# A change to a kernel

A Trainium2 kernel in raw Bass. Each change is traced through the code before it is run; then its result is given, and at the end why.

## The inputs

From the reference program:

~~~python
D_MODEL = 1024
BATCH = 1
SEQ = 256
DEPTH = 2
N_EVEN = (DEPTH + 1) // 2
N_ODD = DEPTH // 2
DIFF_HEADS = 4
DIFF_QK_DIM = 64
DIFF_V_DIM = 2 * DIFF_QK_DIM
ATTN_Q_BLOCK = 128
MOBA_HEADS = 4
MOBA_HEAD_DIM = 128
MOBA_BLOCK = 256
MOBA_TOPK = 3
MOBA_Q_CHUNK = 64
DIFF_QK_W = DIFF_HEADS * 2 * DIFF_QK_DIM
DIFF_V_W = DIFF_HEADS * DIFF_V_DIM
MOBA_W = MOBA_HEADS * MOBA_HEAD_DIM
HY_IN_W = 2 * DIFF_QK_W + DIFF_V_W + 3 * MOBA_W
HY_MIX_W = DIFF_V_W + MOBA_W
GLA_HEADS = 4
GLA_K_W = D_MODEL // 2
GLA_V_W = D_MODEL
GLA_DK = GLA_K_W // GLA_HEADS
GLA_DV = GLA_V_W // GLA_HEADS
GLA_GATE_RANK = 16
GLA_GATE_NORM = 16.0
GLA_CHUNK = 64
GLA_IN_W = 2 * GLA_K_W + 2 * GLA_V_W + GLA_GATE_RANK
D_FF = 4 * D_MODEL
ROPE_THETA = 10000.0
LN_EPS = 1e-5
RMS_EPS = 1e-5
DEEPNORM_ALPHA = (2 * DEPTH) ** 0.25
DEEPNORM_BETA = (8 * DEPTH) ** -0.25
N_MIXERS = 2
N_ATTN_LAYERS = (DEPTH + 1) // 2
N_POOL_LAYERS = DEPTH // 2
GRID_W = 64
EPS = 1e-6
HEAD_DIM = 64
N_KV_HEADS = 4
def setup_inputs(seed=0):
    out = dict(first_inputs(seed))
    for name, value in second_inputs(seed + 1).items():
        if name != "x":
            out[name + "_2"] = value
    return out
def setup_inputs(seed=0):
    import zlib
    import numpy as np
    out = dict(_drawn_inputs(seed))
    spreads = {}
    factors = {'diff_subln': 8.0,
     'gla_b_gate': 8.0,
     'gla_norm': 8.0,
     'attn_norm_2': 3.687,
     'attn_q_gain_2': 8.0,
     'attn_k_gain_2': 7.687,
     'xattn_norm_2': 7.551,
     'mem_norm_2': 5.282,
     'ffn_conv_b_2': 2.941}
    for name, (base, spread) in spreads.items():
        noise = np.random.default_rng([zlib.crc32(name.encode()), seed]).standard_normal(out[name].shape)
        drawn = base * np.exp(spread * noise) if base else spread * noise
        out[name] = jnp.asarray(drawn.astype(out[name].dtype))
    for name, factor in factors.items():
        out[name] = (out[name] * factor).astype(out[name].dtype)
    return out
~~~

## The kernel

This version passes the check below. Parts that the changes do not touch are left out, as marked.

~~~python
from contextlib import ExitStack
import numpy as np
import concourse.bass as bass
from concourse import mybir
from concourse.alu_op_type import AluOpType as ALU
ACT = mybir.ActivationFunctionType
AX = mybir.AxisListType.X
F32 = mybir.dt.float32
F32R = mybir.dt.float32r
BF16 = mybir.dt.bfloat16
U8 = mybir.dt.uint8
P = 128
D = 1024
T = 256
TT = T // P
KT = D // P
D_FF = 4096
D_FF2 = 2816
DEPTH = 2
ALPHA = (2 * DEPTH) ** 0.25
EPS_LN = 1e-5
# ... lines 22 to 25 left out
SLAB = 2048
RING = 4
RAWS = 2
LOOKAHEAD = 3
CH = 512
GLA_COLS = 3088
SQ_GROUPS = D_FF // 256
# ... lines 33 to 39 left out
C_TRI = C_MASK + P
C_ROPE_D = C_TRI + P
C_ROPE_M = C_ROPE_D + 4 * 64
C_ROPE_X = C_ROPE_M + 4 * 128
# ... lines 44 to 50 stand in the diff
XA_P, XA_PT, XA_K, XA_V = 0, 1024, 5632, 7680
PO_M, PO_W = 0, 2048
A_ALL = 9728
class Stage:
    slabs = frees = readies = 0
    def __init__(self, n, evacs, readies=0):
        self.s0, self.f0, self.r0 = Stage.slabs, Stage.frees, Stage.readies
# ... lines 58 to 60 left out
def plan():
    Stage.slabs = Stage.frees = Stage.readies = 0
    st = {}
    st["hy_in"] = Stage(12, 12, 6)
    st["hy_out"] = Stage(4, 0, 2)
    st["ffn0"] = Stage(2 * SQ_GROUPS, SQ_GROUPS)
    st["gla"] = Stage(13, 5 + 8, 4)
    st["gla_out"] = Stage(4, 0, 2)
    st["ffn1"] = Stage(2 * SQ_GROUPS, SQ_GROUPS)
# ... lines 70 to 78 left out
NORMS = ["hy_heads", "ln_mix0", "ln_ffn0", "gla_heads", "ln_mix1", "mem0", "ln_ffn1", "attn", "qk_k", "qk_q0", "qk_q1",
         "xattn0", "ffn0", "mem1", "pool", "xattn1", "ffn1", "final"]
PREPS = ["hy_in", "hy_out", "ffn0", "gla", "gla_out", "ffn1", "mem0", "qkv", "wo", "xq0", "xo0", "conv0", "mem1", "xq1", "xo1", "conv1"]
XNS = ["hy_heads", "gla_heads", "attn", "qk_heads", "xattn0", "x_heads0", "ffn0", "pool", "xattn1", "x_heads1", "ffn1", "final"]
XS = ["mix0", "ffn0", "mix1", "ffn1", "wo", "xo0", "conv0", "pool", "xo1", "conv1"]
QKV_COLS = [D, 0, CH]
# ... lines 85 to 89 left out
def norm_count(name, t=TT - 1):
    return 2 * NORMS.index(name) + t + 1
def at(i, step, k):
    return k if i is None else i * step + k
def build(nc, d):
    st, S = plan()
    out = d["out"]
    with ExitStack() as ctx:
        def sb(name, shape, dt=F32):
            return ctx.enter_context(nc.sbuf_tensor(name, shape, dt))
        def sem(name):
            return ctx.enter_context(nc.semaphore(name))
        raw = sb("raw", [P, RAWS, SLAB])
        wh = sb("wh", [P, RING, SLAB], F32R)
        wl = sb("wl", [P, RING, SLAB], F32R)
        xh = sb("xh", [P, KT, T], F32R)
        xl = sb("xl", [P, KT, T], F32R)
        hh = sb("hh", [P, 2, 2, T], F32R)
        hl = sb("hl", [P, 2, 2, T], F32R)
        X = sb("X", [P, TT, D])
        xn = sb("xn", [P, TT, D])
        arena = sb("arena", [P, A_ALL])
        qk = sb("qk", [P, 16, T])
        gains = sb("gains", [P, 4, D])
        con = sb("con", [P, C_ALL])
        lvmask = sb("lvmask", [P, 8 * P], U8)
        zero_bf = sb("zero_bf", [P, CH], BF16)
        bfc = sb("bfc", [P, 2 * P], BF16)
        lam = sb("lam", [P, 4])
        subln = sb("subln", [P, P])
        qkg = sb("qkg", [P, 2, 64])
        ropeg = sb("ropeg", [P, 4, TT, 64])
        glag = sb("glag", [P, T])
        cw = sb("cw", [P, 2, 4, 2 * FT2])
        var = sb("var", [P, TT, 20])
        rstd = sb("rstd", [P, TT, 20])
# ... lines 126 to 131 stand in the diff
        rr = sb("rr", [P, TT, 24])
        qsc = sb("qsc", [P, TT, 2, 16])
        one_row = sb("one_row", [1, P])
        ps = [ctx.enter_context(nc.psum_tensor(f"ps{i}", [P, CH], F32)) for i in range(8)]
# ... lines 136 to 143 left out
        def ar(col, *dims):
            n = int(np.prod(dims))
            v = arena[:, col:col + n]
            if len(dims) == 2:
                v = v.rearrange("p (a b) -> p a b", b=dims[1])
            elif len(dims) == 3:
                v = v.rearrange("p (a b c) -> p a b c", b=dims[1], c=dims[2])
            return v
        xflat = xn[:, :, :].rearrange("p t d -> p (t d)")
# ... lines 153 to 157 left out
        kd = xn[:, 0, :].rearrange("p (t n) -> p t n", t=TT)
# ... lines 159 to 165 left out
        def bank2(b):
            return ps[b][:, :].rearrange("p (a t) -> p a t", t=T)
        def bank4(b):
            return ps[b][:, :].rearrange("p (a t) -> p a t", t=P)
# ... lines 170 to 173 left out
        def slab_dn(buf, slot):
            return buf[:, slot, :].rearrange("p (k n) -> p k n", n=D)
# ... lines 176 to 180 left out
        slab_used = sem("slab_used")
# ... lines 182 to 191 left out
        cw_done = sem("cw_done")
        gain_loaded = [sem(f"gain_loaded{i}") for i in range(4)]
        pool_init = sem("pool_init")
        pool_order = sem("pool_order")
# ... lines 196 to 201 stand in the diff
        lam_sum = sem("lam_sum")
        lam_exp = sem("lam_exp")
        rope_done = sem("rope_done")
        blk_T = sem("blk_T")
# ... lines 206 to 221 left out
        hid_lo = sem("hid_lo")
# ... lines 223 to 225 left out
        ff_first = sem("ff_first")
# ... lines 227 to 286 left out
        def _(sp):
# ... lines 288 to 300 left out
            def ffn(s0, w1, w2):
# ... lines 302 to 323 left out
            sp.dma_start(X[:, :, :], d["x"][0].rearrange("(t p) d -> p t d", p=P)).then_inc(x_loaded, 16)
# ... lines 325 to 353 left out
            for t in range(TT):
                sp.wait_ge(xn_ready, xn_count("final", t))
                sp.dma_start(out[0, t * P:(t + 1) * P, :], xn[:, t, :]).then_inc(out_done, 16)
            sp.wait_ge(out_done, 16 * TT)
        @block.gpsimd
        def _(pool):
            def gain(k):
                nc.gpsimd.dma_start(gains[:, k % 4, :], d[GAINS[k]].partition_broadcast(P))\
                    .then_inc(gain_loaded[k % 4], 16)
# ... lines 363 to 365 left out
            def step(ins):
                order[0] += 1
                ins.then_inc(pool_order, 1)
                pool.wait_ge(pool_order, order[0])
            def norm(name, nh, scale, eps, ln=False, col=0):
                for t in range(TT):
                    pool.wait_ge(var_ready, norm_count(name, t))
                    dst = rstd[:, t, col:col + nh]
                    src = mv[:, t, 1:2] if ln else var[:, t, col:col + nh]
                    step(nc.gpsimd.tensor_scalar(dst, src, scale, eps, ALU.mult, ALU.add))
                    nc.gpsimd.tensor_tensor(dst, dst, mhalf[:, 0:nh], ALU.pow).then_inc(rstd_ready, 1)
# ... lines 377 to 398 left out
            for k in range(4):
                gain(k)
            pool.wait_ge(pool_init, 3)
            norm("hy_heads", 4, 1.0 / 128, EPS_RMS1)
            norm("ln_mix0", 1, 1.0, EPS_LN, ln=True)
            pool.wait_ge(x_ready, x_count("mix0"))
            gain(4), gain(5)
            step(nc.gpsimd.memset(wup, 0.0))
# ... lines 407 to 413 stand in the diff
            for lv in range(1, len(LEVELS) + 2):
                s = (LEVELS + [P])[lv - 1]
                b2, e2 = two(ar(GL_B, 4, T), s), two(gE[:, lv % 2], s)
                mid = b2[:, :, 0, s - 1:s].to_broadcast([P, 4 * T // (2 * s), s])
# ... lines 418 to 423 left out
            norm("gla_heads", 4, 1.0 / 256, EPS_RMS1)
            pool.wait_ge(xn_ready, xn_count("gla_heads"))
            key_zeros("gqa", range(0, 8, 2))
            load_mem()
            norm("ln_mix1", 1, 1.0, EPS_LN, ln=True)
            pool.wait_ge(x_ready, x_count("mix1"))
            gain(8), gain(9)
# ... lines 431 to 437 stand in the diff
            pool.wait_ge(xn_ready, xn_count("attn"))
            gain(13)
            for name, (h0, nh) in zip(("qk_k", "qk_q0", "qk_q1"), QK_HEADS):
                norm(name, nh, 1.0 / 64, EPS_RMS2, col=h0)
            norm("xattn0", 1, 1.0 / D, EPS_RMS2)
            pool.wait_ge(xn_ready, xn_count("xattn0"))
            gain(14)
            pool.wait_ge(xn_ready, xn_count("x_heads0"))
            load_mem()
            norm("ffn0", 1, 1.0 / D, EPS_RMS2)
            pool.wait_ge(xn_ready, xn_count("ffn0"))
            gain(15)
            norm("mem1", 1, 1.0 / D, EPS_RMS2)
            pool.wait_ge(mem_normed, 2 * TT)
            gain(16)
            pool.wait_ge(hid_lo, 2 * SQ_GROUPS + CV_GROUPS)
            nc.gpsimd.dma_start(ar(PO_M, TT, 4 * T), d["c_pool"].rearrange("(t p) n -> p t n", p=P)).then_inc(pool_loaded, 16)
            nc.gpsimd.dma_start(ar(PO_W, 8, T), d["pool_w"].rearrange("g (k p) n -> p (g k) n", p=P)).then_inc(pool_loaded, 16)
            norm("pool", 1, 1.0 / D, EPS_RMS2)
            pool.wait_ge(xn_ready, xn_count("pool"))
            gain(17)
            for name in ("xattn1", "ffn1", "final"):
                norm(name, 1, 1.0 / D, EPS_RMS2)
        @block.scalar
        def _(act):
            order = [0]
            def step(ins):
                order[0] += 1
                ins.then_inc(act_order, 1)
                act.wait_ge(act_order, order[0])
            def split(s, i=None, dstep=0):
# ... lines 469 to 471 left out
                if s >= RING:
                    act.wait_ge(slab_used, at(i, dstep, s - RING + 1))
                nc.scalar.activation(wh[:, s % RING, :], raw[:, s % RAWS, :], ACT.Copy).then_inc(wh_ready, 1)
            def prep(name, base=0, ts=range(TT)):
                for t in ts:
# ... lines 477 to 480 left out
            def copy_a(stage, k, dst, i=None, nstep=0, base=0):
                s = stage.s0 + k[1]
                act.wait_ge(bank_ready, at(i, nstep, stage.r0 + k[0] + 1))
                nc.scalar.activation(dst(0), ps[base + 2 * (k[0] % 2)][:, :], ACT.Copy).then_inc(bank_free, 1)
                act.wait_ge(slab_used, at(i, 2 * nstep, s + 2))
                nc.scalar.activation(dst(1), ps[base + 2 * (k[0] % 2) + 1][:, :], ACT.Copy).then_inc(bank_free, 1)
            def copy_b(stage, j, dst, scale=1.0, base=0):
                act.wait_ge(slab_used, stage.s0 + j + 1)
                nc.scalar.activation(dst, bank2(base + j % 4), ACT.Copy, scale=scale).then_inc(bank_free, 1)
            def splits(stage, a, b):
                for j in range(a, b):
                    split(stage.s0 + j + LOOKAHEAD)
            def rms_stats(src, w, v, ts=range(TT)):
# ... lines 494 to 499 stand in the diff
                for f in range(0, len(fills), 2):
                    kind, n = fills[f]
                    act.wait_ge(blk_T, base + f + 1)
                    if kind:
                        for a in range(2):
                            kp = key_pairs(kind, n + a * (2 if kind == "gqa" else 1))
                            for u in range(2):
                                hs = slice(64 * u, 64 * u + 64)
# ... lines 508 to 511 left out
            def softmax(pairs, q0):
                def copy_pT(q):
# ... lines 514 to 520 left out
                    nc.scalar.activation(ar(HY_PT, 2, CH)[:, q % 2, 0:w], ps[ring(kind) + q % 2][:, 0:w], ACT.Copy).then_inc(wT_copied, 1)
                for q, (kind, t, j) in enumerate(pairs, q0):
# ... lines 523 to 528 left out
                    for u in range(2):
                        ins = nc.scalar.activation(ar(pa, 2, 2, T)[:, q % 2, u, 0:w], bank2((q - q0) % ring(kind))[:, u, 0:w], ACT.Exp,
                                                   bias=nb[:, t, c + u:c + u + 1],
                                                   scale=qsc[:, t, 0, c + u:c + u + 1] if kind == "gqa" else SCALE[kind],
                                                   accum_out=rs[:, t, c + u:c + u + 1])
# ... lines 534 to 536 left out
            def ffn(name, base):
                stage = st[name]
                s0 = stage.s0
                r, h = ar(SQ_R, 2, CH), ar(SQ_H, 2, CH)
                def group(g, i=None):
                    up = s0 + 2 * g - 1 if g else s0
                    act.wait_ge(slab_used, at(i, 4, up + 1))
                    nc.scalar.activation(r[:, g % 2, :], ps[g % 2][:, :], ACT.Relu).then_inc(bank_free, 1)
                    act.wait_ge(hid_sq, at(i, 2, base + g + 1))
                    nc.scalar.activation(hh[:, g % 2, :, :].rearrange("p k t -> p (k t)"), h[:, g % 2, :], ACT.Copy).then_inc(hid_hi, 1)
                split(s0 + LOOKAHEAD)
                group(0)
                with act.Fori(0, (SQ_GROUPS - 2) // 2) as i:
                    for g in (1, 2):
                        split(s0 + 2 * g - 1 + LOOKAHEAD, i, 4)
# ... lines 552 to 560 stand in the diff
                cg, cv, sg, h = ar(CV_G, 2, 2, T), ar(CV_V, 2, 2, T), ar(CV_S, 2, CH), ar(CV_H, 2, CH)
                def mid(bank, dst, ft, i):
                    for a in range(2):
                        f = at(i, 8, ft + a)
                        ins = nc.scalar.activation(dst[:, a, :], bank2(bank)[:, a, :], ACT.Identity,
                                                   scale=cw[:, l, 1, bass.ds(f, 1)], bias=cw[:, l, 3, bass.ds(f, 1)])
                    ins.then_inc(conv_mid, 1)
                def group(g, i=None):
# ... lines 569 to 571 left out
                    act.wait_ge(slab_used, at(i, 12, up + 1))
# ... lines 573 to 576 left out
                    act.wait_ge(slab_used, at(i, 12, up + 2))
# ... lines 578 to 581 left out
                    nc.scalar.activation(hh[:, g % 2, :, :].rearrange("p k t -> p (k t)"), h[:, g % 2, :], ACT.Copy).then_inc(hid_hi, 1)
# ... lines 583 to 602 left out
            nc.scalar.activation(cw[:, :, :, :].rearrange("p l a j -> p (l a j)"), ps[7][:, 0:16 * FT2], ACT.Copy).then_inc(cw_done, 1)
# ... lines 604 to 608 left out
            for t in range(TT):
                act.wait_ge(pv_done, Q_HY + 6 * t + 4)
                nc.scalar.activation(ar(HY_SQ, TT, CH)[:, t, :], ps[out_bank("diff", t, 0)][:, :], ACT.Square).then_inc(sq_done, 1)
            prep("hy_out")
            splits(st["hy_out"], 1, 3)
# ... lines 614 to 620 stand in the diff
            nc.scalar.activation(hlow, bank2(2)[:, 1, :], ACT.Copy).then_inc(bank_free, 1)
            def qk_copy(j):
                splits(g, 1 + j, 2 + j)
                act.wait_ge(slab_used, g.s0 + 2 + j)
# ... lines 625 to 627 left out
            for t in range(TT):
                act.wait_ge(z_ready, t + 1)
                step(nc.scalar.activation(gTmp[:, t, :], ps[4 + t][:, :], ACT.Abs))
                step(nc.scalar.activation(gTmp[:, t, :], gTmp[:, t, :], ACT.Exp, scale=-1.0))
                nc.scalar.activation(gTmp[:, t, :], gTmp[:, t, :], ACT.Ln, bias=1.0).then_inc(ln_done, 1)
# ... lines 633 to 654 left out
            for t in range(TT):
                rv = ar(A_NAT, TT, 2048)[:, t, D:2 * D]
# ... lines 657 to 661 left out
            for t in range(TT):
                act.wait_ge(go_ready, t + 1)
                for hp in range(2):
                    ins = nc.scalar.activation(xn[:, t, hp * CH:(hp + 1) * CH], ps[t + 2 * hp][:, :], ACT.Square)
# ... lines 666 to 668 left out
            prep("ffn1")
            splits(st["gla_out"], 3, 4)
            rms_stats(mem, mem_loaded, lambda t: 16)
            ffn("ffn1", SQ_GROUPS)
            def splits_stats(stage, x):
                rms_stats(X, x_ready, x_at(x), (0,))
                splits(stage, 1, 3)
                rms_stats(X, x_ready, x_at(x), (1,))
            def keys(l, j):
                copy_b(st[f"mem{l}"], j, xk[:, 2 * j:2 * j + 2, :])
            def mem_values(l, c, base):
# ... lines 680 to 685 stand in the diff
                keys(0, j)
                splits(g, j + 1, j + 2)
            splits(g, 5, 6)
            mem_values(0, 0, 0)
# ... lines 690 to 694 left out
            for c, (h0, nh) in enumerate(QK_HEADS):
                splits(g, 2 * c, 2 * c + 2)
                copy_a(g, (c, 2 * c), lambda t: nat[:, t, QKV_COLS[c]:QKV_COLS[c] + CH], base=4)
                for t in range(TT):
                    e = 2 * c + t
                    act.wait_ge(bank_free, g.f0 + 4 + e + 1)
                    if e >= 2:
                        act.wait_ge(var_ready, norm_count("qk_k", 0) + e - 2)
                    nc.scalar.activation(ar(QK_SQ, 2, CH)[:, e % 2, 0:64 * nh], nat[:, t, 64 * h0:64 * (h0 + nh)], ACT.Square).then_inc(sq_done, 1)
# ... lines 704 to 708 left out
            for l in range(2):
# ... lines 710 to 724 left out
                conv(f"conv{l}", l, 2 * SQ_GROUPS + CV_GROUPS * l, 0)
# ... lines 726 to 745 left out
        def _(dve):
            order = [0]
            def step(ins):
                order[0] += 1
                ins.then_inc(dve_order, 1)
            def sync():
                dve.wait_ge(dve_order, order[0])
            def split(s, i=None, dstep=0):
# ... lines 754 to 756 left out
                nc.vector.tensor_tensor(wl[:, s % RING, :], raw[:, s % RAWS, :], wh[:, s % RING, :].bitcast(F32), ALU.subtract)\
                    .then_inc(wl_ready, 1)
            def splits(stage, a, b):
                for j in range(a, b):
                    split(stage.s0 + j + LOOKAHEAD)
            def prep(name, base=0, ts=range(TT)):
                for t in ts:
                    for half in range(2):
                        dve.wait_ge(xh_done, 4 * PREPS.index(name) + 2 * t + half + 1)
                        part = slice(4 * half, 4 * half + 4), slice(t * P, (t + 1) * P)
                        nc.vector.tensor_tensor(xl[:, part[0], part[1]], bank4(base + t + 2 * half), xh[:, part[0], part[1]].bitcast(F32),
                                                ALU.subtract).then_inc(bank_free, 1)
            def gain(name):
                k = GK[name]
                dve.wait_ge(gain_loaded[k % 4], 16 * (k // 4 + 1))
                return gains[:, k % 4, :]
            def ln_part(c, t, wait_ct, base=0):
                cs = slice(c * CH, (c + 1) * CH)
                wait_ct(c, t)
                step(nc.vector.scalar_tensor_tensor(X[:, t, cs], X[:, t, cs], ALPHA, ps[base + 2 * c + t][:, :], ALU.mult, ALU.add))
                sync()
                step(nc.vector.bn_stats(bst[:, t, c, :], X[:, t, cs]))
                if c == 1:
                    sync()
                    nc.vector.bn_aggr(mv[:, t, :], bst[:, t, :, :].rearrange("p c s -> p (c s)")).then_inc(var_ready, 1)
            def ln_center(kind, l, t):
                gg = gain(f"ln_{kind}_g{l}")
                dve.wait_ge(var_ready, norm_count(f"ln_{kind}{l}", t))
                step(nc.vector.scalar_tensor_tensor(X[:, t, :], X[:, t, :], mv[:, t, 0:1], gg, ALU.subtract, ALU.mult))
            def ln_scale(kind, l, t):
                bb = gain(f"ln_{kind}_b{l}")
                sync()
                dve.wait_ge(rstd_ready, norm_count(f"ln_{kind}{l}", t))
                nc.vector.scalar_tensor_tensor(X[:, t, :], X[:, t, :], rstd[:, t, 0:1], bb, ALU.mult, ALU.add).then_inc(x_ready, 1)
            def ln_mix(l, stage):
                w = wait_a(stage)
                ln_part(0, 0, w), ln_part(1, 0, w)
                ln_center("mix", l, 0), ln_scale("mix", l, 0)
                splits(stage, 1, 2)
                ln_part(0, 1, w)
                splits(stage, 2, 3)
                ln_part(1, 1, w)
# ... lines 799 to 811 stand in the diff
                        dve.wait_ge(bank_ready, stage.r0 + c + 1)
                    else:
                        dve.wait_ge(slab_used, stage.s0 + 2 * c + 2)
                return w
            def wait_ffn(s_end, f):
                def w(c, t):
                    if t == 0:
                        dve.wait_ge(ff_first, f + 1)
                    else:
                        dve.wait_ge(slab_used, s_end)
                return w
            def residual(c, t, wait_ct, base=0):
                cs = slice(c * CH, (c + 1) * CH)
                wait_ct(c, t)
                ins = nc.vector.tensor_tensor(X[:, t, cs], ps[base + 2 * c + t][:, :], X[:, t, cs], ALU.add)
                if c == 1:
                    ins.then_inc(x_ready, 1)
            def residual_rms(stage, name, gain_name):
# ... lines 830 to 832 left out
                rms_apply(name, gain_name, ts=(0,))
# ... lines 834 to 836 left out
                rms_apply(name, gain_name, ts=(1,))
            def rms_apply(name, gain_name, src=X, dst=xn, done=xn_ready, ts=range(TT)):
                gg = gain(gain_name)
                for t in ts:
                    dve.wait_ge(rstd_ready, norm_count(name, t))
                    nc.vector.scalar_tensor_tensor(dst[:, t, :], src[:, t, :], rstd[:, t, 0:1], gg, ALU.mult, ALU.mult).then_inc(done, 1)
            def blocks(base, fills, bank=4):
                for f in range(1, len(fills), 2):
                    kind, n = fills[f]
                    dve.wait_ge(blk_T, base + f + 1)
                    if kind:
                        for a in range(2):
                            kp = key_pairs(kind, n + a * (2 if kind == "gqa" else 1))
                            for u in range(2):
                                hs = slice(64 * u, 64 * u + 64)
# ... lines 852 to 855 left out
            def softmax(pairs, q0, after):
                def post(q):
                    kind, t, j = pairs[q - q0]
                    w = width(kind, t)
                    if kind == "diff":
# ... lines 861 to 867 left out
                        nc.vector.scalar_tensor_tensor(p[:, 0, 0:w], p[:, 0, 0:w], rr[:, t, c:c + 1], p[:, 1, 0:w],
                                                       ALU.mult, ALU.subtract).then_inc(diff_w, 1)
                    else:
# ... lines 871 to 873 left out
                        nc.vector.tensor_copy(ar(pbuf(kind)[1], 2, CH)[:, q % 2, 0:2 * w], ps[ring(kind) + q % 2][:, 0:2 * w]).then_inc(pT_copied, 1)
                for q, (kind, t, j) in enumerate(pairs, q0):
# ... lines 876 to 880 left out
                    if kind == "gqa":
                        ins = nc.vector.tensor_tensor(nb[:, t, c:c + 2], mx[:, t, c:c + 2], qsc[:, t, 1, c:c + 2], ALU.mult)
                    else:
                        ins = nc.vector.tensor_scalar(nb[:, t, c:c + 2], mx[:, t, c:c + 2], -SCALE[kind], None, ALU.mult)
# ... lines 885 to 892 left out
            def heads_out(dst, src, col, n, w, t):
                return nc.vector.tensor_tensor(dst.rearrange("p (h w) -> p h w", w=w), src.rearrange("p (h w) -> p h w", w=w),
                                               rr[:, t, col:col + n].unsqueeze(2).to_broadcast([P, n, w]), ALU.mult)
            def rope(x, tmp, g, half, cos, sin):
                xg = x.rearrange("p (g a h) -> p g a h", a=2, h=half)
                tg = tmp.rearrange("p (g a h) -> p g a h", a=2, h=half)
                for a in range(2):
                    tab = sin[:, a * half:(a + 1) * half].unsqueeze(1).to_broadcast([P, g, half])
                    step(nc.vector.tensor_tensor(tg[:, :, a, :], xg[:, :, 1 - a, :], tab, ALU.mult))
                sync()
                xw = x.rearrange("p (g w) -> p g w", w=2 * half)
                step(nc.vector.tensor_tensor(xw, xw, cos.unsqueeze(1).to_broadcast([P, g, 2 * half]), ALU.mult))
                sync()
                return nc.vector.tensor_tensor(x, x, tmp, ALU.add)
            def ffn(name, base):
                stage = st[name]
                s0 = stage.s0
                r, h = ar(SQ_R, 2, CH), ar(SQ_H, 2, CH)
                def group(g, i=None):
                    dve.wait_ge(bank_free, at(i, 2, stage.f0 + 4 + g + 1))
                    nc.vector.tensor_tensor(h[:, g % 2, :], r[:, g % 2, :], r[:, g % 2, :], ALU.mult).then_inc(hid_sq, 1)
                    dve.wait_ge(hid_hi, at(i, 2, base + g + 1))
                    nc.vector.tensor_tensor(hl[:, g % 2, :, :].rearrange("p k t -> p (k t)"), h[:, g % 2, :],
                                            hh[:, g % 2, :, :].rearrange("p k t -> p (k t)").bitcast(F32), ALU.subtract).then_inc(hid_lo, 1)
                split(s0 + LOOKAHEAD)
                group(0)
                with dve.Fori(0, (SQ_GROUPS - 2) // 2) as i:
                    for g in (1, 2):
                        split(s0 + 2 * g - 1 + LOOKAHEAD, i, 4)
# ... lines 922 to 930 stand in the diff
                cg, cv, sg, h = ar(CV_G, 2, 2, T), ar(CV_V, 2, 2, T), ar(CV_S, 2, CH), ar(CV_H, 2, CH)
                def taps(bank, dst, ft, e, i):
                    dve.wait_ge(conv_mid, at(i, 8, cbase + e + 1))
                    for a in range(2):
                        ins = nc.vector.scalar_tensor_tensor(dst[:, a, 1:T], bank2(bank)[:, a, 0:T - 1], cw[:, l, 0, bass.ds(at(i, 8, ft + a), 1)],
                                                             dst[:, a, 1:T], ALU.mult, ALU.add)
                    ins.then_inc(conv_tap, 1)
                    dve.wait_ge(conv_tap, at(i, 8, cbase + e + 1))
                    for a in range(2):
                        ins = nc.vector.scalar_tensor_tensor(dst[:, a, 0:T - 1], bank2(bank)[:, a, 1:T], cw[:, l, 2, bass.ds(at(i, 8, ft + a), 1)],
                                                             dst[:, a, 0:T - 1], ALU.mult, ALU.add)
                    ins.then_inc(bank_free, 1)
                def group(g, i=None):
# ... lines 944 to 951 left out
                    nc.vector.tensor_tensor(h[:, g % 2, :], sg[:, g % 2, :], cv[:, g % 2].rearrange("p a t -> p (a t)"), ALU.mult).then_inc(hid_sq, 1)
# ... lines 953 to 955 left out
                    nc.vector.tensor_tensor(hl[:, g % 2, :, :].rearrange("p k t -> p (k t)"), h[:, g % 2, :],
                                            hh[:, g % 2, :, :].rearrange("p k t -> p (k t)").bitcast(F32), ALU.subtract).then_inc(hid_lo, 1)
# ... lines 958 to 976 left out
            nc.vector.tensor_reduce(lam[:, 2:4], pairs4[:, :, 0, :], AX, ALU.add).then_inc(lam_sum, 1)
# ... lines 978 to 995 left out
            for t in range(TT):
                rope(nat[:, t, 0:1024], xn[:, 0, :], 16, 32, rope_d[0][:, t, :], rope_d[1][:, t, :]).then_inc(rope_done, 1)
# ... lines 998 to 1000 left out
            for t in range(TT):
                rope(nat[:, t, 1024:2048], xn[:, 0, :], 8, 64, rope_m[0][:, t, :], rope_m[1][:, t, :]).then_inc(rope_done, 1)
# ... lines 1003 to 1007 left out
            step(nc.vector.tensor_scalar(lam[:, 2:3], lam[:, 2:3], LAMBDA_INIT, None, ALU.add))
            blocks(0, HY_FILLS)
            def moba_out(t):
# ... lines 1011 to 1013 left out
                return heads_out(xn[:, t, CH:D], ps[out_bank("moba", t, 0)][:, :], 8, 4, P, t)
            softmax(HY_PAIRS, Q_HY, lambda k: moba_out(0).then_inc(moba_free, 1) if k == 5 else None)
            for t in range(TT):
                dve.wait_ge(sq_done, t + 1)
                nc.vector.tensor_reduce(var[:, t, 0:4], ar(HY_SQ, TT, CH)[:, t, :].rearrange("p (h w) -> p h w", w=P), AX, ALU.add)\
                    .then_inc(var_ready, 1)
            for t in range(TT):
                if t:
                    moba_out(t)
                dve.wait_ge(rstd_ready, t + 1)
                dst = xn[:, t, 0:CH].rearrange("p (h w) -> p h w", w=P)
                step(nc.vector.tensor_tensor(dst, bank4(out_bank("diff", t, 0)), rstd[:, t, 0:4].unsqueeze(2).to_broadcast([P, 4, P]), ALU.mult))
                sync()
                nc.vector.tensor_tensor(dst, dst, subln[:, :].unsqueeze(1).to_broadcast([P, 4, P]), ALU.mult).then_inc(xn_ready, 1)
                prep("hy_out", ts=(t,))
                if t == 0:
                    splits(st["hy_out"], 0, 1)
            ln_mix(0, st["hy_out"])
            prep("ffn0")
            splits(st["hy_out"], 3, 4)
# ... lines 1034 to 1039 stand in the diff
            for t in range(TT):
                dve.wait_ge(ln_done, t + 1)
                nc.vector.scalar_tensor_tensor(gg[:, t, :], ps[4 + t][:, :], 0.0, gTmp[:, t, :], ALU.min, ALU.subtract).then_inc(g_ready, 1)
            splits(g, 2, 5)
            att = ar(GL_ATT, TT, 4, P)
            dve.wait_ge(pool_init, 4)
            def decayed(lv):
# ... lines 1047 to 1052 left out
                nc.vector.tensor_tensor(z2[:, :, 0, :], k2[:, :, 0, :], e2[:, :, 0, :], ALU.mult)
                nc.vector.tensor_tensor(z2[:, :, 1, :], q2[:, :, 1, :], e2[:, :, 1, :], ALU.mult).then_inc(zlev_ready, 1)
# ... lines 1055 to 1067 left out
            for t in range(TT):
                rv = ar(A_NAT, TT, 2048)[:, t, D:2 * D].rearrange("p (h w) -> p h w", w=T)
                dve.wait_ge(r_act, t + 1)
                nc.vector.tensor_tensor(rv, rv, glag[:, :].unsqueeze(1).to_broadcast([P, 4, T]), ALU.mult).then_inc(sr_done, 1)
            splits(st["gla_out"], 0, 1)
            for t in range(TT):
                dve.wait_ge(sq_done, TT + t + 1)
                nc.vector.tensor_reduce(var[:, t, 0:4], xn[:, t, :].rearrange("p (h w) -> p h w", w=T), AX, ALU.add).then_inc(var_ready, 1)
            for t in range(TT):
                dve.wait_ge(rstd_ready, norm_count("gla_heads", t))
                for hp in range(2):
                    step(nc.vector.tensor_tensor(xn[:, t, hp * CH:(hp + 1) * CH].rearrange("p (h w) -> p h w", w=T), bank2(t + 2 * hp),
                                                 rstd[:, t, 2 * hp:2 * hp + 2].unsqueeze(2).to_broadcast([P, 2, T]), ALU.mult))
                sync()
                dve.wait_ge(sr_done, t + 1)
                nc.vector.tensor_tensor(xn[:, t, :], xn[:, t, :], ar(A_NAT, TT, 2048)[:, t, D:2 * D], ALU.mult).then_inc(xn_ready, 1)
                prep("gla_out", ts=(t,))
            ln_mix(1, st["gla_out"])
            prep("ffn1")
            splits(st["gla_out"], 3, 4)
            rms_apply("mem0", "mem_norm0", mem, mem, mem_normed)
# ... lines 1089 to 1096 stand in the diff
            g = st["qkv"]
            nat = ar(A_NAT, TT, 1536)
            def head_sums(c, t):
                h0, nh = QK_HEADS[c]
                dve.wait_ge(sq_done, 2 * TT + 2 * c + t + 1)
                nc.vector.tensor_reduce(var[:, t, h0:h0 + nh], ar(QK_SQ, 2, CH)[:, t, 0:64 * nh].rearrange("p (h w) -> p h w", w=64),
                                        AX, ALU.add).then_inc(var_ready, 1)
            def axial(c, t):
# ... lines 1105 to 1111 left out
                for b in range(2):
                    step(nc.vector.tensor_tensor(t5[:, :, :, b, :], x5[:, :, :, 1 - b, :],
                                                 s5[:, :, b, :].unsqueeze(1).to_broadcast([P, nh, 2, 16]), ALU.mult))
# ... lines 1115 to 1117 left out
                step(nc.vector.tensor_tensor(x3, x3, ropeg[:, k, t, :].unsqueeze(1).to_broadcast([P, nh, 64]), ALU.mult))
# ... lines 1119 to 1123 left out
            for t in range(TT):
                x3 = nat[:, t, D:D + 256].rearrange("p (h w) -> p h w", w=64)
                dve.wait_ge(rstd_ready, norm_count("qk_k", t))
                step(nc.vector.tensor_tensor(x3, x3, rstd[:, t, 16:20].unsqueeze(2).to_broadcast([P, 4, 64]), ALU.mult))
# ... lines 1128 to 1130 left out
                for u in range(2):
                    ins = nc.vector.tensor_tensor(kdt[:, :, u, :], x.rearrange("p (g w) -> p g w", w=64),
                                                  tmp.rearrange("p (g w) -> p g w", w=64), ALU.add)
                ins.then_inc(rope_done, 1)
            for c in (1, 2):
                splits(g, 2 * c, 2 * c + 2)
                for t in range(TT):
# ... lines 1138 to 1140 left out
                    nc.vector.tensor_tensor(x, x, tmp, ALU.add).then_inc(rope_done, 1)
# ... lines 1142 to 1144 left out
            for t in range(TT):
                dve.wait_ge(rstd_ready, norm_count("qk_q1", t))
# ... lines 1147 to 1149 left out
            def qk_heads(t):
# ... lines 1151 to 1154 left out
                heads_out(xn[:, t, CH:D], ps[out_bank("gqa", t, 4)][:, :], 8, 8, 64, t).then_inc(xn_ready, 1)
# ... lines 1156 to 1161 left out
            for l in range(2):
# ... lines 1163 to 1193 left out
                if l == 0:
# ... lines 1195 to 1199 left out
                    for t in range(TT):
                        for c in range(2):
                            cs = slice(c * CH, (c + 1) * CH)
# ... lines 1203 to 1206 left out
                        ins.then_inc(x_ready, 1)
# ... lines 1208 to 1212 left out
        def _(pe):
            def slab(s, i=None, step=0):
                pe.wait_ge(wl_ready, at(i, step, s + 1))
# ... lines 1216 to 1228 left out
            def chunk_a(stage, c, j, i=None, cstep=0, free=None, base=0, between=None):
                for half in range(2):
                    s = stage.s0 + j + half
                    slab(s, i, 2 * cstep)
                    wa, wb = slab_a(wh, s % RING), slab_a(wl, s % RING)
                    for t in range(TT):
# ... lines 1235 to 1239 left out
                        ts = slice(t * P, (t + 1) * P)
                        for k in range(4):
# ... lines 1242 to 1244 left out
                            ins = nc.tensor.matmul(o, xl[:, kt, ts], wa[:, k, :], start=False, stop=(kt == KT - 1))
                        if half == 1 and t == 0:
                            ins.then_inc(bank_ready, 1)
                    ins.then_inc(slab_used, 1)
                    if between:
                        between(half)
            def project_out(stage, src, w, v):
                for t in range(TT):
                    ts = slice(t * P, (t + 1) * P)
                    prep(src, w, v, ts=(t,))
                    for c in range(2):
                        for half in range(2):
                            s = stage.s0 + 2 * c + half
                            slab(s)
                            if c == 0:
                                pe.wait_ge(bank_free, stage.f0 + 2 * t + half + 1)
                            wa, wb = slab_a(wh, s % RING), slab_a(wl, s % RING)
                            o = ps[2 * c + t][:, :]
                            for k in range(4):
                                kt = 4 * half + k
                                nc.tensor.matmul(o, xh[:, kt, ts], wa[:, k, :], start=(kt == 0), stop=False)
                                nc.tensor.matmul(o, xh[:, kt, ts], wb[:, k, :], start=False, stop=False)
                                ins = nc.tensor.matmul(o, xl[:, kt, ts], wa[:, k, :], start=False, stop=(kt == KT - 1))
                            if t == 1:
                                ins.then_inc(slab_used, 1)
                        if t == 0:
                            ins.then_inc(bank_ready, 1)
            def slab_up(s, bank, tiles=(0, 1), i=None, step=0, stage=None):
                slab(s, i, step)
                wa, wb = slab_b(wh, s % RING), slab_b(wl, s % RING)
                for a in tiles:
                    o = bank2(bank)[:, a, :]
                    cs = slice(a * P, (a + 1) * P)
                    for kt in range(KT):
                        if stage and a == tiles[0] and kt % 4 == 0:
                            pe.wait_ge(bank_free, stage.f0 + 3 + kt // 4)
                        nc.tensor.matmul(o, wa[:, kt, cs], xh[:, kt, :], start=(kt == 0), stop=False)
                        nc.tensor.matmul(o, wa[:, kt, cs], xl[:, kt, :], start=False, stop=False)
                        ins = nc.tensor.matmul(o, wb[:, kt, cs], xh[:, kt, :], start=False, stop=(kt == KT - 1))
                ins.then_inc(slab_used, 1)
# ... lines 1285 to 1302 stand in the diff
            def ffn(name, base):
                stage = st[name]
                s0 = stage.s0
# ... lines 1306 to 1314 stand in the diff
                    for g in (1, 2):
# ... lines 1316 to 1323 stand in the diff
                def up(g, i=None):
                    s = s0 + 3 * g - 1 if g else s0
                    for a in range(2):
                        pe.wait_ge(bank_free, at(i, 8, stage.f0 + 2 * g + a + 1))
                        slab_up(s + a, 2 * (g % 2) + a, i=i, step=12, stage=None if g or a else stage)
                def down(g, i=None, last=False):
                    pe.wait_ge(hid_lo, at(i, 4, base + g + 1))
                    slab_down(s0 + 3 * g + 4 if not last else s0 + 3 * g + 2, g % 2, i, 12, last)
# ... lines 1332 to 1334 left out
                with pe.Fori(0, n) as i:
                    for g in range(1, 5):
                        up(g, i)
                        down(g - 1, i)
                for g in range(1 + 4 * n, CV_GROUPS):
                    up(g)
                    down(g - 1)
                down(CV_GROUPS - 1, last=True)
# ... lines 1343 to 1356 left out
            def scores(q, bank, kind, t, j):
# ... lines 1358 to 1360 left out
                ts = slice(t * P, (t + 1) * P)
# ... lines 1362 to 1467 left out
            for t in range(TT):
                nc.tensor.matmul(ps[4 + t][:, :], one_row[:, :], bgate, start=True, stop=False)
                nc.tensor.matmul(ps[4 + t][:, :], hlow[:, t * P:(t + 1) * P], wup, start=False, stop=True).then_inc(z_ready, 1)
# ... lines 1471 to 1478 left out
            def level(lv):
# ... lines 1480 to 1487 left out
                for t in range(1 if lv == 8 else TT):
                    ts = slice(t * P, (t + 1) * P)
# ... lines 1490 to 1541 left out
            for l in range(2):
# ... lines 1543 to 1550 left out
                if l == 0:
# ... lines 1552 to 1556 left out
                    for ct in range(KT):
                        for t in range(TT):
                            lo, hi = (0, P + POOL_REACH) if t == 0 else (P - POOL_REACH, T)
                            ins = nc.tensor.matmul(bank2(4 + ct // 2)[:, ct % 2, lo:hi], xn[:, t, ct * P:(ct + 1) * P],
                                                   M[:, t, (ct // 2) * T + lo:(ct // 2) * T + hi], start=(t == 0), stop=(t == 1),
                                                   skip_group_check=True)
# ... lines 1563 to 1637 left out
~~~

## The check

Each version is built for the chip and then run in the instruction-level simulator with its race detector on. The run must end, and the outputs must be finite and agree with the reference within bounds. A version can fail by a data race, a semaphore race, a deadlock, NaN or inf, wrong values, a read of memory that it has not written, or a refusal by the build. The simulator fills memory that was never written with NaN and refuses most reads of bytes that still belong to an earlier tile.

## Change 1, to the kernel above

~~~diff
--- before.py
+++ after.py
@@ -44,7 +44,7 @@
 C_ALL = C_ROPE_X + 4 * 64
 A_NAT = 0
 HY_P, HY_PT, HY_SQ = 6144, 7168, 8192
-SQ_R, SQ_H = 0, 1024
+SQ_R, SQ_H, SQ_JUNK = 0, 1024, 2048
 CV_G, CV_V, CV_S, CV_H = 0, 1024, 2048, 3072
 GL_G, GL_B, GL_Z, GL_ATT, GL_A01 = 4096, 5120, 6144, 8192, 9216
 QK_SQ, QK_TMP, QK_P, QK_PT = 3072, 4096, 3072, 4096
@@ -126,6 +126,8 @@
         mhalf = sb("mhalf", [P, 20])
         bst = sb("bst", [P, TT, 2, 6])
         mv = sb("mv", [P, TT, 2])
+        lnsum = sb("lnsum", [P, TT, 2])
+        nmean = sb("nmean", [P, TT])
         mx = sb("mx", [P, TT, 24])
         nb = sb("nb", [P, TT, 24])
         rs = sb("rs", [P, TT, 24])
@@ -196,6 +198,7 @@
         dve_order = sem("dve_order")
         act_order = sem("act_order")
         var_ready = sem("var_ready")
+        mean_ready = sem("mean_ready")
         rstd_ready = sem("rstd_ready")
         x_ready = sem("x_ready")
         xn_ready = sem("xn_ready")
@@ -407,7 +410,7 @@
             nc.gpsimd.dma_start(qk_hi[112:128, 0:512], d["gla_w_gate_up"]).then_inc(gla_small, 16)
             nc.gpsimd.dma_start(bgate, d["gla_b_gate"].unsqueeze(0)).then_inc(gla_small, 16)
             nc.gpsimd.memset(arena[:, GL_ATT:GL_ATT + 1024], 0.0).then_inc(pool_init, 1)
-            norm("ln_ffn0", 1, 1.0, EPS_LN, ln=True)
+            norm("ln_ffn0", 1, 1.0 / D, EPS_LN)
             pool.wait_ge(x_ready, x_count("ffn0"))
             gain(6), gain(7)
             pool.wait_ge(b_copied, TT)
@@ -431,7 +434,7 @@
             norm("mem0", 1, 1.0 / D, EPS_RMS2)
             pool.wait_ge(mem_normed, TT)
             gain(10)
-            norm("ln_ffn1", 1, 1.0, EPS_LN, ln=True)
+            norm("ln_ffn1", 1, 1.0 / D, EPS_LN)
             pool.wait_ge(x_ready, x_count("ffn1"))
             gain(11), gain(12)
             norm("attn", 1, 1.0 / D, EPS_RMS2)
@@ -494,6 +497,11 @@
                 for t in ts:
                     act.wait_ge(w, v(t))
                     nc.scalar.activation(xn[:, t, :], src[:, t, :], ACT.Square, accum_out=var[:, t, 0:1]).then_inc(var_ready, 1)
+            def ln_squares(l):
+                for t in range(TT):
+                    act.wait_ge(mean_ready, TT * l + t + 1)
+                    nc.scalar.activation(ar(SQ_JUNK, TT, D)[:, t, :], X[:, t, :], ACT.Square, bias=nmean[:, t:t + 1], accum_out=var[:, t, 0:1])\
+                        .then_inc(var_ready, 1)
             def x_at(name):
                 return lambda t: x_count(name, t)
             def blocks(base, fills, bank=4):
@@ -552,9 +560,9 @@
                         split(s0 + 2 * g + LOOKAHEAD, i, 4)
                         group(g, i)
                 g = SQ_GROUPS - 1
-                splits(stage, 2 * g - 1, 2 * g + 1)
+                splits(stage, 2 * g - 1, 2 * g)
                 group(g)
-                splits(stage, 2 * g + 1, 2 * g + 2)
+                splits(stage, 2 * g, 2 * g + 1)
             def conv(name, l, base, cbase):
                 stage = st[name]
                 s0 = stage.s0
@@ -614,7 +622,9 @@
             prep("ffn0")
             splits(st["hy_out"], 3, 4)
             ffn("ffn0", 0)
+            ln_squares(0)
             prep("gla")
+            splits(st["ffn0"], 2 * SQ_GROUPS - 1, 2 * SQ_GROUPS)
             g = st["gla"]
             splits(g, 0, 1)
             act.wait_ge(slab_used, g.s0 + 1)
@@ -680,6 +690,8 @@
                 copy_a(st[f"mem{l}"], (c, 4 + 2 * c), lambda t: ar(XA_V, TT, D)[:, t, c * CH:(c + 1) * CH], base=base)
             g = st["mem0"]
             prep("mem0")
+            splits(st["ffn1"], 2 * SQ_GROUPS - 1, 2 * SQ_GROUPS)
+            ln_squares(1)
             splits(g, 0, 1)
             rms_stats(X, x_ready, x_at("ffn1"))
             for j in range(4):
@@ -799,13 +811,21 @@
                 ln_center("mix", l, 1), ln_scale("mix", l, 1)
             def ln_ffn(l, f):
                 w = wait_ffn(st[f"ffn{l}"].s0 + 2 * SQ_GROUPS, f)
-                ln_part(0, 0, w, 4), ln_part(1, 0, w, 4)
-                if l:
-                    ln_part(0, 1, w, 4), ln_part(1, 1, w, 4)
-                ln_center("ffn", l, 0), ln_scale("ffn", l, 0)
-                if not l:
-                    ln_part(0, 1, w, 4), ln_part(1, 1, w, 4)
-                ln_center("ffn", l, 1), ln_scale("ffn", l, 1)
+                gg, bb = gain(f"ln_ffn_g{l}"), gain(f"ln_ffn_b{l}")
+                for t in range(TT):
+                    for c in range(2):
+                        cs = slice(c * CH, (c + 1) * CH)
+                        w(c, t)
+                        step(nc.vector.scalar_tensor_tensor(X[:, t, cs], X[:, t, cs], ALPHA, ps[4 + 2 * c + t][:, :], ALU.mult, ALU.add,
+                                                            accum_out=lnsum[:, t, c:c + 1]))
+                    sync()
+                    nc.vector.tensor_scalar(nmean[:, t:t + 1], lnsum[:, t, 0:1], lnsum[:, t, 1:2], -1.0 / D, ALU.add, ALU.mult)\
+                        .then_inc(mean_ready, 1)
+                    dve.wait_ge(mean_ready, TT * l + t + 1)
+                    step(nc.vector.scalar_tensor_tensor(xn[:, t, :], X[:, t, :], nmean[:, t:t + 1], gg, ALU.add, ALU.mult))
+                    sync()
+                    dve.wait_ge(rstd_ready, norm_count(f"ln_ffn{l}", t))
+                    nc.vector.scalar_tensor_tensor(X[:, t, :], xn[:, t, :], rstd[:, t, 0:1], bb, ALU.mult, ALU.add).then_inc(x_ready, 1)
             def wait_a(stage):
                 def w(c, t):
                     if t == 0:
@@ -922,9 +942,9 @@
                         split(s0 + 2 * g + LOOKAHEAD, i, 4)
                         group(g, i)
                 g = SQ_GROUPS - 1
-                splits(stage, 2 * g - 1, 2 * g + 1)
+                splits(stage, 2 * g - 1, 2 * g)
                 group(g)
-                splits(stage, 2 * g + 1, 2 * g + 2)
+                splits(stage, 2 * g, 2 * g + 1)
             def conv(name, l, base, cbase):
                 stage = st[name]
                 s0 = stage.s0
@@ -1034,6 +1054,7 @@
             ffn("ffn0", 0)
             ln_ffn(0, 0)
             prep("gla")
+            splits(st["ffn0"], 2 * SQ_GROUPS - 1, 2 * SQ_GROUPS)
             g = st["gla"]
             splits(g, 0, 2)
             gg = ar(GL_G, TT, CH)
@@ -1089,8 +1110,9 @@
             ffn("ffn1", SQ_GROUPS)
             g = st["mem0"]
             prep("mem0")
+            splits(st["ffn1"], 2 * SQ_GROUPS - 1, 2 * SQ_GROUPS)
+            ln_ffn(1, 1)
             splits(g, 0, 1)
-            ln_ffn(1, 1)
             rms_apply("attn", "attn_norm")
             splits(g, 1, 8)
             prep("qkv", 4)
@@ -1285,18 +1307,20 @@
             def open_down():
                 for b in range(4, 8):
                     nc.tensor.matmul(ps[b][:, :], zero_bf[:, 0:P], zero_bf[:, :], start=True, stop=False, skip_group_check=True)
+            def down_part(s, par, t, c, last=False):
+                wa, wb = slab_dn(wh, s % RING), slab_dn(wl, s % RING)
+                o = ps[4 + 2 * c + t][:, :]
+                ts, cs = slice(t * P, (t + 1) * P), slice(c * CH, (c + 1) * CH)
+                for k in range(2):
+                    nc.tensor.matmul(o, hh[:, par, k, ts], wa[:, k, cs], start=False, stop=False, skip_group_check=True)
+                    nc.tensor.matmul(o, hh[:, par, k, ts], wb[:, k, cs], start=False, stop=False, skip_group_check=True)
+                    ins = nc.tensor.matmul(o, hl[:, par, k, ts], wa[:, k, cs], start=False, stop=last and k == 1, skip_group_check=True)
+                return ins
             def slab_down(s, par, i=None, step=0, last=False):
                 slab(s, i, step)
-                wa, wb = slab_dn(wh, s % RING), slab_dn(wl, s % RING)
                 for t in range(TT):
-                    ts = slice(t * P, (t + 1) * P)
                     for c in range(2):
-                        o = ps[4 + 2 * c + t][:, :]
-                        cs = slice(c * CH, (c + 1) * CH)
-                        for k in range(2):
-                            nc.tensor.matmul(o, hh[:, par, k, ts], wa[:, k, cs], start=False, stop=False, skip_group_check=True)
-                            nc.tensor.matmul(o, hh[:, par, k, ts], wb[:, k, cs], start=False, stop=False, skip_group_check=True)
-                            ins = nc.tensor.matmul(o, hl[:, par, k, ts], wa[:, k, cs], start=False, stop=last and k == 1, skip_group_check=True)
+                        ins = down_part(s, par, t, c, last)
                     if last and t == 0:
                         ins.then_inc(ff_first, 1)
                 ins.then_inc(slab_used, 1)
@@ -1306,9 +1330,9 @@
                 def up(g, i=None):
                     pe.wait_ge(bank_free, at(i, 2, stage.f0 + g + 3))
                     slab_up(s0 + 2 * g - 1 if g else s0, g % 2, i=i, step=4, stage=None if g else stage)
-                def down(g, i=None, last=False):
+                def down(g, i=None):
                     pe.wait_ge(hid_lo, at(i, 2, base + g + 1))
-                    slab_down(s0 + 2 * g + 2 if not last else s0 + 2 * g + 1, g % 2, i, 4, last)
+                    slab_down(s0 + 2 * g + 2, g % 2, i, 4)
                 open_down()
                 up(0)
                 with pe.Fori(0, (SQ_GROUPS - 2) // 2) as i:
@@ -1316,8 +1340,20 @@
                         up(g, i)
                         down(g - 1, i)
                 up(SQ_GROUPS - 1)
-                down(SQ_GROUPS - 2)
-                down(SQ_GROUPS - 1, last=True)
+                g, s = SQ_GROUPS - 2, s0 + 2 * SQ_GROUPS - 2
+                pe.wait_ge(hid_lo, base + g + 1)
+                slab(s)
+                for t, c in ((0, 0), (0, 1), (1, 0)):
+                    down_part(s, g % 2, t, c)
+                pe.wait_ge(hid_lo, base + g + 2)
+                slab(s + 1)
+                for c in range(2):
+                    ins = down_part(s + 1, (g + 1) % 2, 0, c, last=True)
+                ins.then_inc(ff_first, 1)
+                down_part(s, g % 2, 1, 1).then_inc(slab_used, 1)
+                for c in range(2):
+                    ins = down_part(s + 1, (g + 1) % 2, 1, c, last=True)
+                ins.then_inc(slab_used, 1)
             def conv(name, base):
                 stage = st[name]
                 s0 = stage.s0
~~~

### Trace

1. The diff, in order.
 - `SQ_JUNK = 2048` names arena columns 2048..4095.
 - New tiles are `lnsum` (16 B per partition) and `nmean` (8 B), with a new semaphore `mean_ready`.
 - Pool's `norm("ln_ffn0")` and `norm("ln_ffn1")` now read `var` with scale 1/D.
 - ACT gains `ln_squares(l)`: it reads X and `nmean`, and writes SQ_JUNK and `var[:, t, 0:1]`.
 - The ACT and DVE ffn tails each do one split fewer. The last split moves after `prep("gla")` or `prep("mem0")`.
 - `ln_ffn` is rewritten on DVE, using xn as scratch. `ln_ffn(1, 1)` moves before `splits(g, 0, 1)`.
 - PE: `down_part` is factored out, and the last two down slabs are interleaved over banks 4..7.

2. Slab numbers, with SQ_GROUPS = 16. The loop makes 7 trips, g = 1..14. Up(g) uses s0+2g-1 and down(g) uses s0+2g+2, so use order ends 27 (up 14), 28 (down 13), 29 (up 15), 30, 31. Old tail splits j = 29, 30, then 31 made s0+32, 33, 34. New: j = 29, group(15), j = 30, then j = 31 after the prep. The sequence is the same, with none doubled or lost, on both ACT and DVE. `splits(g, 0, 1)` follows with g.s0+3 = s0+35 (gla follows ffn0 in the plan).

3. Can a split overwrite a slab in use? Split s waits `slab_used >= s - RING + 1`. s0+32 needs s0+29 (slab 28 done), s0+33 needs s0+30 (slab 29), and s0+34 needs s0+31 (slab 30). In the new tail slab 30 increments at `down_part(s, g % 2, 1, 1).then_inc(slab_used, 1)`, its fourth and last part. Slab 31 increments at its own last part. The Trainium skill's PSUM page says matmuls start and complete in program order, so the increments cover all earlier reads. Closed.

4. PE tail coverage. Slab 30 parts: (0,0), (0,1), (1,0), then (1,1); slab 31: (0,0), (0,1), then (1,0), (1,1). Each bank 4+2c+t gets slab 30 before slab 31, with stop on the latter. Hidden data: par 0 for g = 14, par 1 for g = 15. Waits `hid_lo` base+15 and base+16 match down(14) and down(15). `ff_first` fires after banks 4 and 6 are final; what remains goes to banks 7, 5, 7. DVE at t = 0 reads 4 and 6, so no bank is shared. At t = 1 it waits `slab_used` s0+32, the end. No collision.

5. Does a cycle arise? ACT: split 32, group(15) (needs slab_used s0+30, from up 15), split 33, then `ln_squares`, which waits mean_ready 1. DVE: group(15), split 33, then `ln_ffn`, which waits `ff_first`. PE needs hid_lo 16 and wl_ready s0+32 for slab 31. That slab is split at j = 28, inside the loop. So PE finishes without any moved split. DVE t = 0 raises mean_ready to 1, ACT raises var_ready, Pool raises rstd_ready, DVE finishes X; t = 1 likewise to 2. Then prep, then split 34. For mem0, both ACT and DVE do prep, split 34, LN, split 35. PE may stall at mem0's slab 3 meanwhile, but LN needs nothing more from PE. Pool reaches `norm("ln_ffn1")` after mem_normed, which DVE raised before ffn1. Gain 8, if it is ln_ffn_b1, is loaded after mix1; the GAINS list is not printed, but hoisting the two gain waits past no Pool dependency on `ln_ffn` itself leaves the order the old code had. No cycle found.

6. Semaphore values. `mean_ready` is incremented by DVE only: l = 0 gives 1, 2 and l = 1 gives 3, 4, matching `TT * l + t + 1`. `var_ready` for ln_ffn0 (index 2) expects 5, 6; ACT now supplies them. For ln_ffn1 (index 6), 13, 14 come after mem0's 11, 12 from the same ACT queue, and attn's 15, 16 follow x_ready. The increments form one chain.

7. Is `var[:, t, 0:1]` overwritten before Pool read it? mem0's var: Pool read, rstd_ready, DVE `rms_apply("mem0")`, later mean_ready, then ACT writes. Ordered. `rstd`: Pool waits mem_normed before ln_ffn1, x_ready mix0 before ln_ffn0, and x_ready ffn0/ffn1 afterwards. Ordered.

8. X and nmean. Two accumulating steps write X halves and lnsum; `sync()` waits for both; the tensor_scalar computes (s0+s1)*(-1/D) and raises mean_ready. DVE then waits on it, as the Vector page demands for a same-engine [P,1] scalar. ACT and DVE both only read X until rstd_ready, which implies ACT's square for t completed; only then does DVE overwrite X. `sync()` precedes the read of xn. The result (x-mean)*g*rstd+b is layer norm, with var sum/D + eps to the power -0.5.

9. Does SQ_JUNK hit live data? SQ_R/SQ_H end at 2048. GLA's natural rows (0..4095) are written by ACT after prep, which follows x_ready of both rows, hence both squares. Before ffn1 columns 3072..4095 held `rv`, last read by DVE before gla xn_ready, and 2048..3071 the values, last read by PE before `go_ready`. Keys start at 5632. Closed.

10. Does xn as scratch hit live data? Before l = 0: hy_out transposes are finished, as DVE's prep waited on them. Before l = 1: ACT's mem squares into xn precede rstd_ready mem0. Afterwards ACT's `rms_stats` writes xn only after x_ready. `bgate` is loaded by Pool before `ln_ffn(0)` and read after; its view is left out, as are several xn views (lines 153 to 165). No printed line places it in xn, so this is an open residue, not a finding.

11. PSUM after LN: banks 4..7 used to be guarded at l = 1 by DVE's later splits. Now `splits(g, 0, 1)` also follows the reads, so the guard is tighter.

12. Space. Printed tiles with FT2 = 22 and C_MASK taken as 128 sum to about 210320 B of about 212,800; growth is 24 B (64 B if each tile is padded). C_MASK is left out, so the total is not exact; the growth is tiny. Operands: accum_out and an fp32 [P,1] bias are legal forms on DVE and ACT; `scalar_tensor_tensor` with an accumulator depends on the builder.

13. Forecast: no fault follows from the printed lines. The riskiest new access is DVE's overwrite of X while ACT squares it, closed by the `rstd_ready` wait at `norm_count(f"ln_ffn{l}", t)`. Residual doubt rests on the hidden xn views. A pass is expected.

Verdict before the run: it passes the check (chance of passing: 84 in 100).

### Result

The version passed the check.

## Why change 1 passed

A near version deadlocked:

~~~text
DeadlockException: Deadlock detected!
simulate(): machine quiescent with 49 timeline(s) still parked — deadlock:
  core 0 I-1338: parked on SemWait { wait: SyncWait { sync_type: semaphore, id: 125, ant_name: Some("mean_ready"), wait_mode: sem_ge_imm, wait_value: Some(4), wait_reg: None }, receive_overhead_ns: 8 }
  core 0 I-238: parked on SemWait { wait: SyncWait { sync_type: semaphore, id: 103, ant_name: Some("wl_ready"), wait_mode: sem_ge_imm, wait_value: Some(101), wait_reg: None }, receive_overhead_ns: 0 }
[cut]
~~~

From that version to this one:

~~~diff
--- before.py
+++ after.py
@@ -810,5 +810,5 @@
                 ln_part(1, 1, w)
                 ln_center("mix", l, 1), ln_scale("mix", l, 1)
-            def ln_ffn(l, f, splits_between=None):
+            def ln_ffn(l, f):
                 w = wait_ffn(st[f"ffn{l}"].s0 + 2 * SQ_GROUPS, f)
                 gg, bb = gain(f"ln_ffn_g{l}"), gain(f"ln_ffn_b{l}")
@@ -827,6 +827,4 @@
                     dve.wait_ge(rstd_ready, norm_count(f"ln_ffn{l}", t))
                     nc.vector.scalar_tensor_tensor(X[:, t, :], xn[:, t, :], rstd[:, t, 0:1], bb, ALU.mult, ALU.add).then_inc(x_ready, 1)
-                    if t == 0 and splits_between:
-                        splits(*splits_between)
             def wait_a(stage):
                 def w(c, t):
@@ -1114,5 +1112,6 @@
             prep("mem0")
             splits(st["ffn1"], 2 * SQ_GROUPS - 1, 2 * SQ_GROUPS)
-            ln_ffn(1, 1, splits_between=(g, 0, 1))
+            ln_ffn(1, 1)
+            splits(g, 0, 1)
             rms_apply("attn", "attn_norm")
             splits(g, 1, 8)
~~~

The easiest place to break is the new rendezvous in the second layer norm. ACT's `ln_squares(1)` waits `act.wait_ge(mean_ready, TT * l + t + 1)`, which is 3 and then 4, before ACT reaches its own `splits(g, 0, 1)`. DVE must therefore raise both means before it asks for that slab. Here DVE runs `ln_ffn(1, 1)` and then `splits(g, 0, 1)`, the same order as ACT, so both increments come first.

The near version put the split inside, at `if t == 0 and splits_between:`. DVE then needed ACT's half of the slab while `mean_ready` stood at 3. ACT was parked on 4, exactly the value in the message. The second parked wait agrees. Slabs before mem0 number 12+4+32+13+4+32 = 97, and j = 0 with LOOKAHEAD 3 is slab 100, whose consumer waits `wl_ready` 101. The message does not name that waiter's engine: PE's `slab` waits for this value, and a left-out SP line that refills `raw` may wait for it too. Either way, only DVE's `split` raises `wl_ready`, so DVE had not finished slab 100.

DVE's wait on `wh_ready` is on a left-out line of `split`. The subtraction reads `wh`, which only ACT's `split` writes, so that wait is inferred.

The rule comes from the code and the message: an engine may not wait on a peer's later instruction while that peer waits on its own later increment. The simulator run shows no chip result; a chip is not run.

The trace in hindsight. The forecast was right. Step 5 decided it: "For mem0, both ACT and DVE do prep, split 34, LN, split 35", which is the agreement of order that the near version lacked. Step 6's values 3, 4 for l = 1 match the parked wait on 4.

Step 13 named the overwrite of X as the riskiest access; the near run shows the split order was the tighter place.

Step 10 rested on left-out xn views and on `bgate`, step 5 on the unprinted gain list, step 9 on inference about where mem lies, and step 12 on C_MASK taken as 128. The pass shows that none of these made a fault in the simulator, and that the build accepts `accum_out` on `scalar_tensor_tensor`; it does not print the missing lines.

To carry over. When a change makes two engines hand values back and forth inside a phase, list each engine's shared slab splits and handshake waits in program order, and check that neither engine needs the other's split before giving the increment the other is parked on.
